# A change to a kernel

A Trainium2 kernel in raw Bass. Each change is traced through the code before it is run; then its result is given, and at the end why.

## The inputs

From the reference program:

~~~python
D_MODEL = 1024
BATCH = 1
SEQ = 512
DEPTH = 1
CTX_LEN = 256
GRID_W = 64
HEAD_DIM = 64
BRANCH_WIDTH = 512
N_BRANCH = 3
A_HEADS = 8
A_KV_HEADS = 2
WINDOW = 128
B_HEADS = 8
B_KV_HEADS = 2
C_HEADS = 4
C_DK = 128
C_DV = 128
CHUNK = 64
BLOCK = 128
D_FF = 2816
CONV_W = 3
ROPE_THETA = 10000.0
AXIS_ROPE_DIM = HEAD_DIM // 2
N_MOD = 6
EPS = 1e-6
NEG_BIG = -1e30
PROJ_SIZES = (A_HEADS * HEAD_DIM, A_KV_HEADS * HEAD_DIM, A_KV_HEADS * HEAD_DIM,
              B_HEADS * HEAD_DIM, B_KV_HEADS * HEAD_DIM, B_KV_HEADS * HEAD_DIM,
              C_HEADS * C_DK, C_HEADS * C_DK, C_HEADS * C_DK, C_HEADS * C_DV, C_HEADS * C_DV,
              N_BRANCH * D_MODEL)
PROJ_WIDTH = sum(PROJ_SIZES)
DEPTH_2 = 2
N_MEM = 256
ROPE_THETA_2 = 500000.0
Q_BLOCK = 128
MLA_HEADS = 8
MLA_NOPE = 64
MLA_ROPE = 32
MLA_V = 64
MLA_Q_LORA = 384
MLA_KV_LORA = 256
SGU_GROUPS = 4
SGU_GROUP_DIM = 64
SGU_WIDTH = SGU_GROUPS * SGU_GROUP_DIM
SGU_CHUNK = 128
DIFF_HEADS = 4
DIFF_QK_DIM = 32
def setup_inputs(seed=0):
    out = dict(first_inputs(seed))
    for name, value in second_inputs(seed + 1).items():
        if name != "x":
            out[name + "_2"] = value
    return out
def setup_inputs(seed=0):
    import zlib
    import numpy as np
    out = dict(_drawn_inputs(seed))
    spreads = {}
    factors = {'norm_mix': 4.802,
     'sink_a': 8.0,
     'qn_b': 8.0,
     'kn_b': 8.0,
     'gn_c': 6.491,
     'b_dw': 4.158,
     'mla_cq_g_2': 8.0,
     'mla_ckv_g_2': 4.38,
     'diff_lam_k1_2': 4.438,
     'diff_lam_k2_2': 3.819,
     'ffn_conv_b_2': 5.833,
     'sgu_norm_g_2': 3.589,
     'sgu_b_s_2': 3.56,
     'diff_sub_g_2': 2.933}
    for name, (base, spread) in spreads.items():
        noise = np.random.default_rng([zlib.crc32(name.encode()), seed]).standard_normal(out[name].shape)
        drawn = base * np.exp(spread * noise) if base else spread * noise
        out[name] = jnp.asarray(drawn.astype(out[name].dtype))
    for name, factor in factors.items():
        out[name] = (out[name] * factor).astype(out[name].dtype)
    return out
~~~

## The kernel

This version passes the check below. Parts that the changes do not touch are left out, as marked.

~~~python
from contextlib import ExitStack
import numpy as np
import concourse.bass as bass
from concourse import mybir
F32 = mybir.dt.float32
F32R = mybir.dt.float32r
I32 = mybir.dt.int32
ALU = mybir.AluOpType
ACT = mybir.ActivationFunctionType
AX = mybir.AxisListType
P = 128
D = 1024
KT = D // P
T = 512
TB = T // P
CT = 256
CB = CT // P
ALLT = CT + T
FF = 2816
FT = FF // P
HD = 64
# ... lines 22 to 31 left out
C_HEADS = 4
SLAB = 16
RING = 4
# ... lines 35 to 37 left out
SQUARES = 4
# ... lines 39 to 72 left out
B2_AT = {}
# ... lines 74 to 77 left out
    B2_AT[_name] = _at
# ... lines 79 to 92 left out
    at, places = 0, {}
# ... lines 94 to 110 left out
def build_program(nc, stream, xT_in, ctxT_in, memT_in, pos_in, const_in, axial_in, par1_in, par2_in, out):
    stack = ExitStack()
    with stack:
# ... lines 114 to 123 left out
        def same_place(name, of, shape, dt, at=0):
            return nc.alloc_sbuf_tensor_at(own_name(name), shape, dt, offset=place[of] + at)
# ... lines 126 to 144 left out
        xT = sb("xT", [P, KT, T])
        hT = sb("hT", [P, KT, T])
        h_lo = same_place("h_lo", "hT", [P, KT, T], F32R)
        h_hi = sb("h_hi", [P, KT, T], F32R)
# ... lines 149 to 160 left out
        class Signal:
            def __init__(self, role, count, shares=None):
                role = shares or role
                if role not in roles:
                    roles[role] = stack.enter_context(nc.semaphore(role))
                self.sem, self.start = roles[role], used_here.get(role, 0)
                used_here[role] = self.start + count
            def at(self, n):
                return n + self.start
# ... lines 170 to 212 left out
            def round_to(self, act, slab, last):
                while self.rounded <= min(slab, last - 1):
                    self.round(act, self.rounded)
                    self.rounded += 1
            def round_second(self, act, slab):
                if self.rounded == slab and slab < self.limit:
                    self.round(act, slab, free=True)
                    self.rounded += 1
# ... lines 221 to 224 left out
            def halve_to(self, dve, slab, last):
                while self.halved <= min(slab, last - 1):
                    self.halve(dve, self.halved)
                    self.halved += 1
# ... lines 229 to 297 left out
        ws = Stream()
        ws.limit, ws.rounded, ws.halved = RING_SLABS, WHOLE_SLABS, WHOLE_SLABS
        def stage(name, tensor=None, scalar=None, vector=None, gpsimd=None, sync=None):
# ... lines 301 to 324 left out
        def keep_busy(pe, times, b):
            for _ in range(times):
                nc.tensor.matmul(bank[:, b, 0:P], con("ident"), con("ident"), start=True, stop=True)
        class Split:
            def __init__(self, hi, lo, whole=None):
                self.whole, self.hi, self.lo, self.ready, self.waited, self.base, self.by_turns = whole, hi, lo, None, 0, 0, None
# ... lines 331 to 426 left out
                return tiles[0][2]["at"] // SLAB
# ... lines 428 to 476 left out
            def gpsimd(pool):
                if norm:
                    norm.gpsimd(pool)
                if pool_also:
                    pool_also(pool)
# ... lines 482 to 486 left out
        def weights_still(at, kts, x, cols=slice(None), first=0):
# ... lines 488 to 618 left out
            def gpsimd(self, pool):
                for k in range(1, 2 * self.halved, 2):
                    j = self.jobs[0]
                    pool.wait_ge(self.upper_ready.sem, self.upper_ready.at(k + 1))
                    nc.gpsimd.tensor_tensor(j["end"][2](k), j["out"](k), j["end"][1](k).bitcast(F32), ALU.subtract)\
                        .then_inc(self.lower_by_pool.sem, 1)
                for n, j in enumerate(self.jobs):
                    if j["end"] and j["end"][0] == "times":
                        for k in range(j["tiles"]):
                            pool.wait_ge(self.normed.sem, self.normed.at(self.starts[n] + k + 1))
                            nc.gpsimd.tensor_tensor(j["out"](k), j["end"][1](k), j["src"](k), ALU.mult)
# ... lines 630 to 670 left out
            def sum(self, pe, n):
                if n == KT - 2:
                    pe.wait_ge(self.first_out.sem, self.first_out.at(1))
                    pe.wait_ge(self.squares_added.sem, self.squares_added.at(KT - 2))
                    nc.tensor.matmul(bank[:, 0, :], con("ones"), self.square_place(0), start=True, stop=False)
                if n == KT - 1:
                    pe.wait_ge(self.square_ready.sem, self.square_ready.at(KT))
                    nc.tensor.matmul(bank[:, 0, :], con("ones"), self.square_place(KT - 1), start=False, stop=True)\
                        .then_inc(self.square_summed.sem, 1)
# ... lines 680 to 693 left out
            def next_rms(self, act):
                if self.to is not None:
                    return
                act.wait_ge(self.next_square_summed.sem, self.next_square_summed.at(KT))
                root_of_mean(act, self.next_scale, bank[:, 1, :]).then_inc(self.next_scale_ready.sem, 1)
# ... lines 699 to 709 left out
            def next_squares(self, act):
                if self.to is not None:
                    return
                for n in range(KT):
                    self.wait_added(act, n)
                    if n >= SQUARES:
                        act.wait_ge(self.next_square_summed.sem, self.next_square_summed.at(n - SQUARES + 1))
                    nc.scalar.activation(self.squares[:, n % SQUARES, :], xT[:, n, :], ACT.Square)\
                        .then_inc(self.next_square_ready.sem, 1)
            def read_first(self, dve):
                dve.wait_ge(self.square_ready.sem, self.square_ready.at(1))
                nc.vector.tensor_copy(self.raw[:, 0, :], bank[:, 0, :]).then_inc(self.first_out.sem, 1)
# ... lines 722 to 734 left out
            def gpsimd(self, pool):
                for n in self.pool_tiles:
                    pool.wait_ge(self.normed.sem, self.normed.at(n + 1))
                    nc.gpsimd.tensor_tensor(xT[:, n, :], xT[:, n, :], self.raw[:, n, :], ALU.add)\
                        .then_inc(self.added_by_pool.sem, 1)
# ... lines 740 to 749 left out
            def vector(dve):
                for n, (raw, _, cos, sin, _) in enumerate(jobs):
                    if n >= 2:
                        dve.wait_ge(roped.sem, roped.at(n - 1))
                    nc.vector.tensor_tensor(work[:, n % 2, :], raw, cos, ALU.mult)
                    dve.wait_ge(rotated.sem, rotated.at(n + 1))
                    nc.vector.tensor_tensor(work[:, 2 + n % 2, :], bank[:, n % 4, :], sin, ALU.mult)\
                        .then_inc(by_sin.sem, 1)
            def gpsimd(pool):
                for n in range(n_jobs):
                    pool.wait_ge(by_sin.sem, by_sin.at(n + 1))
                    nc.gpsimd.tensor_tensor(jobs[n][4], work[:, n % 2, :], work[:, 2 + n % 2, :], ALU.add)\
                        .then_inc(roped.sem, 1)
# ... lines 763 to 909 left out
            def gpsimd(pool):
                for u in range(N):
                    pool.wait_ge(inverse_ready.sem, inverse_ready.at(u + 1))
                    p = probs[:, u % 2, 0:MEM]
                    nc.gpsimd.tensor_tensor(p, p, stat[:, u % 2, 2, 0:1].to_broadcast([P, MEM]), ALU.mult).then_inc(probs_ready.sem, 1)
            stage(name, tensor=tensor, scalar=scalar, vector=vector, gpsimd=gpsimd)
        class Beside:
            def __init__(self, tiles, upto, turns, rounds, table=None, spare=None):
                self.tiles, self.upto, self.turns, self.rounds = tiles, upto, turns, rounds
                self.table, self.spare = table, spare
                self.blocks, self.read = 0, 0
                self.tile_done = Signal("tile_done", len(tiles))
                self.tile_read = Signal("out_by_act", len(tiles))
                self.turned = Signal("rotated", len(turns))
                self.by_sin = Signal("by_sin", len(turns))
# ... lines 925 to 932 left out
                    last = ws.mm(pe, self.tiles[m]["at"] + k, 1, bank[:, 7, :], (h_hi[:, k, :], h_lo[:, k, :]), True, k == 0, k == KT - 1)
# ... lines 934 to 941 left out
            def scalar(self, act, u):
                while self.read < self.upto[u] // KT:
                    tile = self.tiles[self.read]
                    act.wait_ge(self.tile_done.sem, self.tile_done.at(self.read + 1))
                    nc.scalar.activation(tile["out"], bank[:, 7, :], ACT.Copy, scale=tile["scale"]).then_inc(self.tile_read.sem, 1)
                    self.read += 1
                if u in self.rounds:
                    ws.round_to(act, self.rounds[u], ws.limit)
            def sines(self, dve, u):
                if u in self.turns:
                    m = self.turns.index(u)
                    dve.wait_ge(self.turned.sem, self.turned.at(m + 1))
                    nc.vector.tensor_tensor(self.spare, bank[:, 7, :], self.table[:, 1, :], ALU.mult).then_inc(self.by_sin.sem, 1)
            def vector(self, dve, u):
                if u - 1 in self.turns:
                    out = self.tiles[self.turns.index(u - 1)]["out"]
                    nc.vector.tensor_tensor(out, out, self.table[:, 0, :], ALU.mult)
                    dve.drain()
                    nc.vector.tensor_tensor(out, out, self.spare, ALU.add)
                if u in self.rounds:
                    ws.halve_to(dve, self.rounds[u], ws.limit)
        def paired_attention(name, pairs, unit_of, read_out, work, beside, sink=None):
# ... lines 964 to 983 left out
            def tensor(pe):
# ... lines 985 to 992 left out
                def transposes(u, b):
# ... lines 994 to 1008 left out
                    last.then_inc(turned[b].sem, 1)
# ... lines 1010 to 1038 left out
            def scalar(act):
                def exps(u):
                    w = units[u]["width"]
                    if u >= 2:
                        b = len(groups(u - 2)) - 1
                        act.wait_ge(turned[b].sem, turned[b].at(thirds[u - 1] if b == 2 else u - 1))
# ... lines 1045 to 1052 left out
                for u in range(N):
                    if u + 1 < N:
                        exps(u + 1)
                    _, first, end = groups(u)[1]
                    act.wait_ge(turned[1].sem, turned[1].at(u + 1))
# ... lines 1058 to 1060 left out
            def vector(dve):
# ... lines 1062 to 1075 left out
                def copy(u, b):
                    if b < len(groups(u)):
                        _, first, end = groups(u)[b]
                        dve.wait_ge(turned[b].sem, turned[b].at(thirds[u + 1] if b == 2 else u + 1))
                        nc.vector.tensor_copy(probsT[:, u % 2, first * P:end * P], bank[:, 4, 0:(end - first) * P]).then_inc(probs_out[b].sem, 1)
# ... lines 1081 to 1102 left out
            def gpsimd(pool):
                for u in range(N):
                    pool.wait_ge(inverse_ready.sem, inverse_ready.at(u + 1))
                    for g in range(2):
                        p = probs[:, u % 2, g, 0:units[u]["keys"] * P]
                        nc.gpsimd.tensor_tensor(p, p, stat[:, u % 2, 2, g:g + 1].to_broadcast([P, p.shape[1]]), ALU.mult)\
                            .then_inc(probs_ready.sem, 1)
            stage(name, tensor=tensor, scalar=scalar, vector=vector, gpsimd=gpsimd)
        def two_attentions(name, latent, dq, dk, dv, read_latent, read_diff, work, neg_lam):
# ... lines 1112 to 1119 left out
            turned = [Signal(f"turned{g}", N) for g in range(2)]
# ... lines 1121 to 1135 left out
            def tensor(pe):
# ... lines 1137 to 1150 left out
                def transposes(u):
                    for g in range(2):
# ... lines 1153 to 1160 left out
                        last.then_inc(turned[g].sem, 1)
# ... lines 1162 to 1203 left out
            def scalar(act):
                def exps(u):
                    for g in range(2):
                        act.wait_ge(max_ready.sem, max_ready.at(2 * u + g + 1))
                        if u >= 2:
                            act.wait_ge(turned[g].sem, turned[g].at(u - 1))
# ... lines 1210 to 1219 left out
                def copy(u):
                    act.wait_ge(turned[0].sem, turned[0].at(u + 1))
# ... lines 1222 to 1234 left out
            def vector(dve):
# ... lines 1236 to 1256 left out
                def copy(u):
                    dve.wait_ge(turned[1].sem, turned[1].at(u + 1))
# ... lines 1259 to 1284 left out
            def gpsimd(pool):
                for u in range(N):
                    pool.wait_ge(inverse_ready.sem, inverse_ready.at(u + 1))
                    for g in range(2):
                        p = probs[:, u % 2, g, :]
# ... lines 1290 to 1296 stand in the diff
            center_ready = Signal("center_ready", FT)
# ... lines 1298 to 1304 stand in the diff
                for n in range(FT):
                    if n == rest and between:
                        between()
                    if split:
                        split(eng, first_slab + n + SLABS_AHEAD, ws.limit)
                    body(n, n)
            places = x.hi.shape[1]
            rounded = Signal("operand_rounded", FT)
            split = Signal("operand_split", FT)
            used = Signal("operand_used", FT)
            sum_done = post.sum_done if post else Signal("tile_done", KT)
            def down(pe):
# ... lines 1317 to 1322 left out
                pe.wait_ge(split.sem, split.at(EARLY))
# ... lines 1324 to 1333 left out
                for k in range(EARLY, FT - 2):
                    pe.wait_ge(split.sem, split.at(k + 1))
                    for n in range(KT):
                        product(k, n)
                pe.wait_ge(split.sem, split.at(FT))
# ... lines 1339 to 1348 left out
            def tensor(pe):
                def products(n, j):
                    out_ap = pair(j)
                    pe.wait_ge(slab_split, ws.count(first_slab, n) - WHOLE_SLABS)
# ... lines 1353 to 1362 left out
                    last.then_inc(pair_done.sem, 1)
                def two_pairs():
                    ws.first_two(pe, first_slab)
                    pe.wait_ge(banks_free.sem, banks_free.at(2))
                    def part_of(n, k):
# ... lines 1368 to 1373 left out
                        if k == KT - 1 and n % 2:
                            last.then_inc(pair_done.sem, 1)
# ... lines 1376 to 1381 left out
                    for n in range(4):
                        for k in range(TOGETHER, KT):
# ... lines 1384 to 1393 stand in the diff
            def scalar(act):
                def upper(k):
                    act.wait_ge(gated_ready.sem, gated_ready.at(k + 3))
                    if k < EARLY:
                        out = early[:, k, :]
# ... lines 1399 to 1402 left out
                    nc.scalar.activation(out, x.whole[:, k, :], ACT.Copy).then_inc(rounded.sem, 1)
                def first_uppers():
# ... lines 1405 to 1411 stand in the diff
                        col = n + s * FT
                        last = nc.scalar.activation(work[:, j % 2, s, :], out_ap[s], ACT.Identity,
                                                    bias=conv_b(col), scale=conv_w(2 * FT + col))
                    last.then_inc(center_ready.sem, 1)
                    act.wait_ge(banks_free.sem, banks_free.at(n + (1 + per_turn)))
                    s = 0 if on_first else 1
                    nc.scalar.activation(work[:, j % 2, s, :], work[:, j % 2, s, :], func).then_inc(acted.sem, 1)
# ... lines 1419 to 1426 stand in the diff
                    if EARLY <= k + 2 < FT:
                        upper(k + 2)
                    ws.round_to(act, (at_down + k * KT) // SLAB + SLABS_AHEAD, ws.limit)
                outs(act, "act")
                if post:
# ... lines 1432 to 1434 left out
                    ws.round_second(act, (at_down + FT * KT) // SLAB + 1)
# ... lines 1436 to 1438 left out
            def vector(dve):
                nc.vector.memset(small[:, 255:256], 0.0).then_inc(banks_free.sem, per_turn)
                def lower(k):
                    dve.wait_ge(rounded.sem, rounded.at(k + 1))
                    hi = early[:, k, :] if k < EARLY else x.hi[:, k % places, :]
                    nc.vector.tensor_tensor(x.lo[:, k, :], x.whole[:, k, :], hi.bitcast(F32), ALU.subtract).then_inc(split.sem, 1)
                def first_lowers():
                    for k in range(EARLY):
                        lower(k)
                def taps(n, j):
                    dve.wait_ge(center_ready.sem, center_ready.at(n + 1))
                    out_ap = pair(j)
                    for lo, tap in ((1, 0), (0, 2)):
                        for s in range(2):
                            col = n + (s * FT + tap * 2 * FT)
                            w = work[:, j % 2, s, lo:lo + T - 1]
                            last = nc.vector.scalar_tensor_tensor(w, out_ap[s][:, 1 - lo:T - lo], conv_w(col), w,
                                                                  ALU.mult, ALU.add)
# ... lines 1457 to 1466 stand in the diff
                    ws.halve_to(dve, (at_down + k * KT) // SLAB + SLABS_AHEAD, ws.limit)
                outs(dve, "dve")
                if post:
                    if not post.left:
                        post.read_first(dve)
                    for n in range(KT):
                        post.add_square(dve, n)
                    if post.left:
                        ws.halve_to(dve, (at_down + FT * KT) // SLAB + 1, ws.limit)
                    else:
                        post.vector(dve, (at_down + FT * KT) // SLAB + 1)
            def gpsimd(pool):
                def gate(n, j):
# ... lines 1480 to 1486 stand in the diff
                    post.gpsimd(pool)
            def outs(eng, which):
                for n, (engine, read_out) in enumerate(read_outs):
                    if engine == which:
                        eng.wait_ge(sum_done.sem, sum_done.at(n + 1))
                        read_out(eng, bank[:, n, :])
            def feed(sp):
                if sync:
                    ws.feed(sp, first_slab + FT + RING - 1)
# ... lines 1496 to 1501 left out
        def project(name, at, x, post):
            rounded = Signal("operand_rounded", KT)
            x.ready = Signal("operand_split", KT)
            def tensor(pe):
                keep_busy(pe, 12, 7)
                for n in range(KT):
# ... lines 1508 to 1510 left out
                    if n >= 2:
# ... lines 1512 to 1518 stand in the diff
                    nc.scalar.activation(x.hi[:, k, :], x.whole[:, k, :], ACT.Copy).then_inc(rounded.sem, 1)
                for n in range(KT):
# ... lines 1521 to 1529 stand in the diff
                    dve.wait_ge(rounded.sem, rounded.at(k + 1))
                    nc.vector.tensor_tensor(x.lo[:, k, :], x.whole[:, k, :], x.hi[:, k, :].bitcast(F32), ALU.subtract)\
# ... lines 1532 to 1542 stand in the diff
            first_k, first_v, first_q = at_k // SLAB, at_v // SLAB, AT_QUERY // SLAB
            AHEAD = (4, 5, 6, 7, 0, 1, 2, 3)
# ... lines 1545 to 1547 left out
            mem_squares = hT[:, 0:4, :].rearrange("p k (e n) -> p (k e) n", e=2)
            mem_scale = hT[:, 4, 0:MEM]
            rounded = Signal("operand_rounded", KT)
            x.ready = Signal("operand_split", KT)
# ... lines 1552 to 1568 left out
            def tensor(pe):
# ... lines 1570 to 1590 left out
                def next_sums(which):
                    for n in which:
                        if n == 0:
                            pe.wait_ge(post.scale_ready.sem, post.scale_ready.at(1))
                        pe.wait_ge(post.next_square_ready.sem, post.next_square_ready.at(n + 1))
                        nc.tensor.matmul(bank[:, 0, :], con("ones"), post.squares[:, n % SQUARES, :], start=n == 0, stop=n == KT - 1)\
                            .then_inc(post.next_square_summed.sem, 1)
# ... lines 1598 to 1654 left out
            def scalar(act):
                def leave(n):
                    nc.scalar.activation(post.raw[:, n, :], bank[:, n, :], ACT.Copy).then_inc(y_left.sem, 1)
# ... lines 1658 to 1664 left out
                def next_squares(which):
                    for n in which:
                        act.wait_ge(added.sem, added.at(n + 1))
                        if n >= SQUARES:
                            act.wait_ge(post.next_square_summed.sem, post.next_square_summed.at(n - SQUARES + 1))
                        nc.scalar.activation(post.squares[:, n % SQUARES, :], xT[:, AHEAD[n], :], ACT.Square)\
                            .then_inc(post.next_square_ready.sem, 1)
                def round_h(which):
                    for k in which:
                        act.wait_ge(h_normed.sem, h_normed.at(k + 1))
                        nc.scalar.activation(h_hi[:, k, :], hT[:, k, :], ACT.Copy).then_inc(h_rounded.sem, 1)
# ... lines 1676 to 1682 left out
                for g in range(2):
                    nc.scalar.activation(post.squares[:, 2 + g, :], x.whole[:, REST + g, :], ACT.Square).then_inc(sub_squared.sem, 1)
# ... lines 1685 to 1736 left out
            def vector(dve):
                def new_x(n):
# ... lines 1739 to 1743 left out
                    nc.vector.tensor_tensor(xT[:, t, :], xT[:, t, :], post.raw[:, t, :], ALU.add).then_inc(added.sem, 1)
# ... lines 1745 to 1752 left out
                def lower(k):
                    dve.wait_ge(rounded.sem, rounded.at(k + 1))
                    nc.vector.tensor_tensor(x.lo[:, k, :], x.whole[:, k, :], x.hi[:, k, :].bitcast(F32), ALU.subtract)\
                        .then_inc(x.ready.sem, 1)
# ... lines 1757 to 1785 left out
                dve.wait_ge(post.scale_ready.sem, post.scale_ready.at(1))
# ... lines 1787 to 1806 left out
        def scan_branch(keys, gates, q, v, y, work):
# ... lines 1808 to 1829 left out
            def split(ap, m):
# ... lines 1831 to 2187 left out
        with ExitStack() as s:
# ... lines 2189 to 2280 left out
            norm = Norms([
                dict(src=lambda k: xT[:, k, :], tiles=KT, cols=T, ones=con("ones"), inv=1.0 / D,
                     gain=lambda k: gain_x[:, k, 0:1], out=lambda k: hT[:, k, :],
                     end=("split", split_hi, split_lo, lambda k: mod[:, k, 0:1])),
                dict(src=lambda k: ctxT[:, k, :], tiles=KT, cols=CT, ones=con("ones"), inv=1.0 / D,
                     gain=lambda k: gain_x[:, k, 1:2], out=lambda k: hcT[:, k, :],
                     end=("split", lambda k: hc_hi[:, k, :], lambda k: hc_lo[:, k, :], lambda k: mod[:, k, 1:2]))],
                squares, x_scales, load_context, loaded=(1, ctx_in), splits=[(h, 0), (hc, KT)], given=True)
# ... lines 2289 to 2310 left out
        def load_x(sp):
            sp.dma_start(axial[:, :, :], axial_in).then_inc(axial_loaded.sem, 16)
            ws.feed(sp, FRONT + 5)
            sp.dma_start(xT[:, :, :], xT_in).then_inc(x_again.sem, 16)
        with ExitStack() as here:
# ... lines 2316 to 2318 left out
            with ExitStack() as f:
                cg = same_place("cg", "gates", [P, C_HEADS, T], F32)
                work = same_place("ropeB", "gates", [P, 2, T], F32, C_HEADS * T * 4)
                squares = tmp("squaresB", [P, 6, T], f)
# ... lines 2323 to 2374 left out
                turns = [(kA[:, CT:ALLT], 4)] + [(qkB[:, n, :], None) for n in range(4)] + [(kB[:, CT:ALLT], None)]
# ... lines 2376 to 2439 left out
        with ExitStack() as here:
# ... lines 2441 to 2539 left out
            def angles(dve, n):
                two_pi = 2 * np.pi
                parts, left = [], two_pi
# ... lines 2543 to 2571 left out
            merged_parts = Split(h_hi, same_place("merged_lo", "merged", [P, KT, T], F32R), merged)
            linear("out", [("dve", T, weights_still(B1_AT["out"] + n * KT, KT, merged_parts), residual(n)) for n in range(KT)],
                   banks=7, operands=[merged_parts], sync=load_positions,
# ... lines 2575 to 2581 stand in the diff
                    work = tmp(f"conv{which}", [P, 3, 2, T], here)
# ... lines 2583 to 2592 stand in the diff
            squares = tmp("squaresF", [P, SQUARES, T], here)
            scales = tmp("scalesF", [P, 2, T], here)
            up_down("1", B1_AT, ACT.Silu, False, col(par1, PAR1["conv_w"]), col(par1, PAR1["conv_b"]),
                    lambda h: Norms([dict(src=lambda k: xT[:, k, :], tiles=KT, cols=T, ones=con("ones"), inv=1.0 / D,
                                          gain=lambda k: gain_f[:, k:k + 1], out=lambda k: hT[:, k, :],
                                          end=("split", split_hi, split_lo, lambda k: mod[:, 3 * KT + k, 0:1]))],
                                    squares, scales, splits=[(h, 0)]),
                    lambda n: ("dve", lambda dve, ps: nc.vector.scalar_tensor_tensor(
                        xT[:, n, :], ps, mod[:, 5 * KT + n, 0:1], xT[:, n, :], ALU.mult, ALU.add)))
# ... lines 2602 to 2607 left out
        mix = tmp("mix", [P, KT, T], phase)
        mix_lo = same_place("mix_lo", "mix", [P, KT, T], F32R)
        raw = tmp("raw", [P, KT, T], phase)
        squares2 = tmp("squares2", [P, SQUARES, T], phase)
        scales2 = tmp("scales2", [P, 2, T], phase)
        def p2(name, n=1, at=0):
            return par2[:, PAR2[name] + at:PAR2[name] + at + n]
        def one_norm(name, src, gain, out, tiles=KT, cols=T, ones="ones", width=D, end=None):
            return dict(src=src, tiles=tiles, cols=cols, ones=con(ones), inv=1.0 / width, gain=gain, out=out, end=end)
        class Lead:
            def __init__(self, gain, squares, scales, post=None, final_gain=None, at_end=None):
                self.gain, self.squares, self.post, self.final_gain, self.at_end = gain, squares, post, final_gain, at_end
                self.scale, self.first_scale = scales[:, 0, :], squares(0, 1)
                self.sums = 1 if post else 2
                self.normed = Signal("normed", KT if post else 0)
                self.added = Signal("added_by_dve", KT if post else 0)
                self.upper_ready = Signal("upper_ready", KT)
                self.lower_ready = Signal("lower_ready", KT)
                self.square_ready = Signal("square_ready", self.sums * KT)
                self.squares_added = Signal("squares_added", self.sums)
                self.square_summed = Signal("square_summed", 1)
                self.first_root = Signal("next_scale_ready", 1 if final_gain else 0)
                self.product_ready = Signal("sum_read", 1 if final_gain else 0)
                self.root_ready = Signal("scaled", 1 if final_gain else 0)
                self.scale_ready = Signal("scale_ready", 1)
                self.turned = Signal("rotated", 1)
                self.column_ready = Signal("sum_read_by_act", 1)
            def scalar(self, act):
                for k in range(KT):
                    if self.post:
                        act.wait_ge(self.added.sem, self.added.at(k + 1))
                    nc.scalar.activation(h_hi[:, k, :], xT[:, k, :], ACT.Identity, scale=self.gain(k)).then_inc(self.upper_ready.sem, 1)
                    nc.scalar.activation(self.squares(0, k), xT[:, k, :], ACT.Square).then_inc(self.square_ready.sem, 1)
                    if self.final_gain:
                        nc.scalar.activation(self.squares(1, k), xT[:, k, :], ACT.Square, scale=self.final_gain(k))\
                            .then_inc(self.square_ready.sem, 1)
            def vector(self, dve, halves):
# ... lines 2645 to 2651 left out
                def add(k):
                    dve.wait_ge(self.normed.sem, self.normed.at(k + 1))
                    nc.vector.tensor_tensor(xT[:, k, :], xT[:, k, :], post.raw[:, k, :], ALU.add).then_inc(self.added.sem, 1)
                def lower(k):
                    dve.wait_ge(self.upper_ready.sem, self.upper_ready.at(k + 1))
                    nc.vector.scalar_tensor_tensor(h_lo[:, k, :], xT[:, k, :], self.gain(k), h_hi[:, k, :].bitcast(F32),
                                                   ALU.mult, ALU.subtract).then_inc(self.lower_ready.sem, 1)
                def total(k):
                    for m in range(self.sums):
                        dve.wait_ge(self.square_ready.sem, self.square_ready.at(self.sums * k + m + 1))
# ... lines 2662 to 2686 left out
                if self.final_gain:
# ... lines 2688 to 2692 left out
                    nc.vector.tensor_tensor(self.scale, self.scale, self.first_scale, ALU.mult).then_inc(self.scale_ready.sem, 1)
                halves[1]()
                dve.wait_ge(self.scale_ready.sem, self.scale_ready.at(1))
            def sum(self, pe):
                for m in range(self.sums):
                    pe.wait_ge(self.squares_added.sem, self.squares_added.at(m + 1))
                    last = nc.tensor.matmul(bank[:, 6 + m, :], con("ones"), self.squares(m, 0), start=True, stop=True)
                last.then_inc(self.square_summed.sem, 1)
            def root(self, act):
                act.wait_ge(self.square_summed.sem, self.square_summed.at(1))
                if self.final_gain:
                    root_of_mean(act, self.first_scale, bank[:, 6, :]).then_inc(self.first_root.sem, 1)
                    act.wait_ge(self.product_ready.sem, self.product_ready.at(1))
                    root_of_mean(act, self.scale, self.scale).then_inc(self.root_ready.sem, 1)
                else:
                    root_of_mean(act, self.scale, bank[:, 6, :]).then_inc(self.scale_ready.sem, 1)
            def turn(self, pe):
                pe.wait_ge(self.scale_ready.sem, self.scale_ready.at(1))
                for tb in range(TB):
                    last = nc.tensor.matmul(bank[:, 7, tb:tb + 1], self.scale[:, tb * P:(tb + 1) * P], con("ident", 1), start=True, stop=True)
                last.then_inc(self.turned.sem, 1)
            def columns(self, act, dst):
                act.wait_ge(self.turned.sem, self.turned.at(1))
                nc.scalar.activation(dst, bank[:, 7, 0:TB], ACT.Copy).then_inc(self.column_ready.sem, 1)
            def times_final(self, dve, k):
                nc.vector.scalar_tensor_tensor(xT[:, k, :], xT[:, k, :], self.final_gain(k), self.first_scale, ALU.mult, ALU.mult)
        def layer_body(l, post_before):
# ... lines 2720 to 2722 left out
            def load_params(sp):
# ... lines 2724 to 2727 left out
            with ExitStack() as here:
# ... lines 2729 to 2734 left out
                with ExitStack() as s:
# ... lines 2736 to 2744 left out
                    if l == 0:
                        lead = Lead(lambda k: both_gains[:, k:k + 1], lambda m, k: (raw if m else q)[:, k, :], scales2,
                                    final_gain=lambda k: p1("norm_final", 1, k))
                    else:
                        lead = Lead(lambda k: p2("mix_pre", 1, k), lambda m, k: q[:, k, :], scales2, post=post_before)
# ... lines 2750 to 2817 left out
                    def rope_one(dve, n):
                        _, raw_ap, _, _, cos, sin = ropes[n]
                        dve.wait_ge(turned_by.sem, turned_by.at(n + 1))
                        nc.vector.tensor_tensor(mix[:, 3 + n % 2, :], bank[:, 6 + n % 2, :], sin, ALU.mult).then_inc(by_sin.sem, 1)
# ... lines 2822 to 2900 left out
                    def columns_wait(dve):
                        dve.wait_ge(lead.column_ready.sem, lead.column_ready.at(1))
# ... lines 2903 to 2964 left out
                with ExitStack() as a:
# ... lines 2966 to 2968 left out
                    units = [dict(scores=[(q[:, 2 * t + g, tb * P:(tb + 1) * P], k[:, 2 * t + g, :]) for g in range(2)],
                                  values=[[v[:, j, t, g * 64:(g + 1) * 64] for g in range(2)] for j in range(TB)])
# ... lines 2971 to 2978 stand in the diff
                def issue(self, sp):
                    sp.dma_start(self.dst, memT_in).then_inc(self.loaded.sem, 16)
            with ExitStack() as here:
# ... lines 2982 to 2984 left out
                mem_lo = same_place("mem_lo", "memT", [P, KT, MEM], F32R)
                mem_hi = tmp("mem_hi", [P, KT, MEM], here, F32R)
                mix_and_memory(Split(h_hi, mix_lo, mix), PostNorm(lambda n: p2("mix_post", 1, n), raw, squares2, scales2, by_pool=False),
                               memT, mem_hi, mem_lo, lambda j: k[:, j, :],
                               lambda half, tb: v[:, tb, 2 * half:2 * half + 2, :].rearrange("p h n -> p (h n)"),
# ... lines 2990 to 3003 stand in the diff
            ws.base, ws.fed, ws.begun, ws.rounded, ws.halved = ws.base + slabs, ws.fed - slabs, 0, ws.rounded - slabs, ws.halved - slabs
# ... lines 3005 to 3009 left out
    def put(name, a, at=0):
# ... lines 3011 to 3063 left out
def weight_stream(w):
    blocks = []
    def still(m, cols, tiles=None):
# ... lines 3067 to 3082 left out
    pair = [np.r_[g * HD:(g + 1) * HD, (g + 4) * HD:(g + 5) * HD] for g in range(4)]
    still(w_in, tiles(12, 1536))
    moving(w_in[:, 3072:3584], 4)
    for at in (0, 768):
# ... lines 3087 to 3136 left out
def host_layout(w):
# ... lines 3138 to 3141 left out
    par1 = table(PAR1, PAR1_W, dict(
# ... lines 3143 to 3145 left out
        conv_w=conv_cols(w["w_dw"][0]), conv_b=cols(w["b_dw"][0]), norm_final=cols(w["norm_final"]),
        sink=rows(w["sink_a"][0])))
    par2 = []
    for l in range(LAYERS):
        lam_init = 0.8 - 0.6 * np.exp(-0.3 * l)
        par2.append(table(PAR2, PAR2_W, dict(
# ... lines 3152 to 3154 left out
            ffn_pre=cols(w["ffn_pre_g_2"][l]), ffn_post=cols(w["ffn_post_g_2"][l]),
            conv_w=conv_cols(w["ffn_conv_w_2"][l]), conv_b=cols(w["ffn_conv_b_2"][l]),
# ... lines 3157 to 3175 left out
~~~

## The check

Each version is built for the chip and then run in the instruction-level simulator with its race detector on. The run must end, and the outputs must be finite and agree with the reference within bounds. A version can fail by a data race, a semaphore race, a deadlock, NaN or inf, wrong values, a read of memory that it has not written, or a refusal by the build. The simulator fills memory that was never written with NaN and refuses most reads of bytes that still belong to an earlier tile. The race detector takes semaphore waits and drains, with what follows from them, as order. Queue order serves between TensorE's matmuls and transposes, except in the row-tile case below; on another engine it does not order a compute instruction's write after an earlier compute instruction's read, whatever the distance. It also counts as data races, when nothing orders them, two engines on one PSUM bank and 32-partition quadrant, reads included; two matmuls from different row tiles of one tiling mode into one bank and quadrant; and two Pool instructions in which different Q7 cores both read or both write the same 16 partitions, the cores being counted from each operand's start partition. A wait on an engine's compute instruction covers its earlier compute instructions. Most reads of SBUF or PSUM bytes last written under another tensor's name are refused, padding included.

## Change 1, to the kernel above

~~~diff
--- before.py
+++ after.py
@@ -1290,7 +1290,7 @@
                         nc.gpsimd.tensor_tensor(p, p, stat[:, u % 2, 2, g:g + 1].to_broadcast([P, T]), ALU.mult)\
                             .then_inc(probs_ready.sem, 1)
             stage(name, tensor=tensor, scalar=scalar, vector=vector, gpsimd=gpsimd)
-        def ffn(name, at, h, conv_w, conv_b, func, on_first, gated, work, norm, at_down, x, early, read_outs=(), post=None, sync=None):
+        def ffn(name, at, h, conv_w, conv_b, func, on_first, gated, work, norm, at_down, x, early, read_outs=(), post=None, sync=None, lead=None):
             EARLY = 2
             per_turn, rest = RING, RING + FT % RING
             pair_done = Signal("pair_done", FT)
@@ -1298,7 +1298,10 @@
             banks_free = Signal("banks_free", FT + per_turn)
             acted = Signal("acted", FT)
             gated_ready = Signal("gated", FT + 2)
+            pair_scaled = Signal("pair_scaled", FT) if lead else pair_done
             first_slab = at // SLAB
+            if lead:
+                h.ready, h.waited = lead.lower_ready, 0
             def pair(j):
                 return [bank[:, 2 * (j % 4) + s, :] for s in range(2)]
             def loop(eng, body, split=None, between=None):
@@ -1384,10 +1387,17 @@
                             first = part_of(n, k)
                             if n == 2 and k == TOGETHER:
                                 first.then_inc(slab_begun, 1)
-                norm.sums(pe, range(1))
-                keep_busy(pe, 10 if norm.given else 16, 5)
+                if lead:
+                    keep_busy(pe, 10, 3)
+                else:
+                    norm.sums(pe, range(1))
+                    keep_busy(pe, 16, 5)
                 two_pairs()
+                if lead:
+                    lead.sum(pe)
                 for j in range(2, FT):
+                    if lead and j == 3:
+                        pe.wait_ge(lead.scale_ready.sem, lead.scale_ready.at(1))
                     products(j, j)
                 ws.begun += FT - 2
                 down(pe)
@@ -1405,7 +1415,7 @@
                     for k in range(EARLY):
                         upper(k)
                 def centers(n, j):
-                    act.wait_ge(pair_done.sem, pair_done.at(n + 1))
+                    act.wait_ge(pair_scaled.sem, pair_scaled.at(n + 1))
                     act.wait_ge(gated_ready.sem, gated_ready.at(n + 1))
                     out_ap = pair(j)
                     for s in range(2):
@@ -1419,8 +1429,15 @@
                 if not post:
                     logs_with_exps(act)
                 ws.round_to(act, first_slab, ws.limit)
-                norm.halfway_scalar = lambda act: ws.round_second(act, first_slab + 1)
-                norm.scalar(act)
+                if lead:
+                    ws.round_second(act, first_slab + 1)
+                    lead.scalar(act)
+                    ws.round_to(act, first_slab + 2, ws.limit)
+                    lead.root(act)
+                    ws.round_to(act, first_slab + 3, ws.limit)
+                else:
+                    norm.halfway_scalar = lambda act: ws.round_second(act, first_slab + 1)
+                    norm.scalar(act)
                 loop(act, centers, ws.round_to, first_uppers)
                 logs_with_exps(act)
                 for k in range(FT):
@@ -1457,10 +1474,26 @@
                         if tap == 0:
                             dve.drain()
                     last.then_inc(banks_free.sem, 1)
+                def scale_pair(n):
+                    dve.wait_ge(pair_done.sem, pair_done.at(n + 1))
+                    for out_ap in pair(n):
+                        last = nc.vector.tensor_tensor(out_ap, out_ap, lead.scale, ALU.mult)
+                    last.then_inc(pair_scaled.sem, 1)
+                def scaled_taps(n, j):
+                    if n >= 2:
+                        scale_pair(n)
+                    taps(n, j)
                 ws.halve_to(dve, first_slab, ws.limit)
-                norm.halfway_vector = lambda dve: ws.halve_to(dve, first_slab + 1, ws.limit)
-                norm.vector(dve)
-                loop(dve, taps, ws.halve_to, first_lowers)
+                if lead:
+                    ws.halve_to(dve, first_slab + 1, ws.limit)
+                    lead.vector(dve, [lambda: ws.halve_to(dve, first_slab + 2, ws.limit), lambda: None])
+                    scale_pair(0)
+                    scale_pair(1)
+                    ws.halve_to(dve, first_slab + 3, ws.limit)
+                else:
+                    norm.halfway_vector = lambda dve: ws.halve_to(dve, first_slab + 1, ws.limit)
+                    norm.vector(dve)
+                loop(dve, scaled_taps if lead else taps, ws.halve_to, first_lowers)
                 for k in range(FT):
                     if EARLY <= k + 2 < FT:
                         lower(k + 2)
@@ -1480,7 +1513,8 @@
                     pool.wait_ge(acted.sem, acted.at(n + 1))
                     nc.gpsimd.tensor_tensor(gated(n), work[:, j % 2, 0, :], work[:, j % 2, 1, :], ALU.mult)\
                         .then_inc(gated_ready.sem, 1)
-                norm.gpsimd(pool)
+                if not lead:
+                    norm.gpsimd(pool)
                 nc.gpsimd.memset(small[:, 254:255], 0.0).then_inc(gated_ready.sem, 2)
                 loop(pool, gate)
                 if post and not post.left:
@@ -1512,7 +1546,6 @@
                         post.sum(pe, n - 2)
                 post.sum(pe, KT - 2)
                 post.sum(pe, KT - 1)
-                post.next_sums(pe)
             def scalar(act):
                 ws.round_to(act, at // SLAB, ws.limit)
                 for k in range(KT):
@@ -1521,9 +1554,6 @@
                     ws.round_to(act, (at + n * KT + KT - 1) // SLAB + SLABS_AHEAD, ws.limit)
                     post.square(act, n)
                 post.rms(act)
-                ws.round_second(act, (at + KT * KT) // SLAB + 1)
-                post.next_squares(act)
-                post.next_rms(act)
             def vector(dve):
                 ws.halve_to(dve, at // SLAB, ws.limit)
                 for k in range(KT):
@@ -1532,11 +1562,8 @@
                         .then_inc(x.ready.sem, 1)
                 for n in range(KT):
                     ws.halve_to(dve, (at + n * KT + KT - 1) // SLAB + SLABS_AHEAD, ws.limit)
-                    if n == 0:
-                        post.read_first(dve)
                     post.add_square(dve, n)
-                post.vector(dve, (at + KT * KT) // SLAB + 1)
-            stage(name, tensor=tensor, scalar=scalar, vector=vector, gpsimd=post.gpsimd)
+            stage(name, tensor=tensor, scalar=scalar, vector=vector)
         def mix_and_memory(x, post, memT, mem_hi, mem_lo, k_out, v_out, h_gain, sub_gain, sync):
             TILES, REST = 4, KT - 2
             at, at_k, at_v = B2_AT["mix"], B2_AT["mk"], B2_AT["mv"]
@@ -2575,7 +2602,7 @@
                    also={("dve", 0): mod_end, ("dve", 2): lambda dve: angles(dve, 0), ("dve", 4): lambda dve: angles(dve, 1),
                          ("act", 6): sines}, pe_also={0: lambda pe: mod_reduce(pe, MOD_GROUPS - 1)})
         branches.close()
-        def up_down(which, at, func, on_first, conv_w, conv_b, norm_of, down_out=None, post=None, work=None, sync=None, early_of=None):
+        def up_down(which, at, func, on_first, conv_w, conv_b, norm_of, down_out=None, post=None, work=None, sync=None, early_of=None, lead_of=None):
             with ExitStack() as here:
                 gated = tmp(f"gated{which}", [P, FT, T], here)
                 if work is None:
@@ -2583,10 +2610,10 @@
                 h = Split(h_hi, h_lo)
                 ffn(f"up_down{which}", at["up"], h, conv_w, conv_b, func, on_first,
                     lambda n: gated[:, bass.ds(n, 1), :].rearrange("p o n -> p (o n)") if not isinstance(n, int)
-                    else gated[:, n, :], work, norm_of(h), at["down"], Split(h_hi, same_place(f"gated_lo{which}", f"gated{which}", [P, FT, T], F32R),
+                    else gated[:, n, :], work, norm_of and norm_of(h), at["down"], Split(h_hi, same_place(f"gated_lo{which}", f"gated{which}", [P, FT, T], F32R),
                                                            gated), same_place(f"early{which}", early_of or f"conv{which}",
                                                                                [P, 2, T], F32R, 4 * T * 4),
-                    [down_out(n) for n in range(KT)] if down_out else (), post and post(), sync)
+                    [down_out(n) for n in range(KT)] if down_out else (), post and post(), sync, lead_of and lead_of(gated))
         def col(table, start):
             return lambda n: table[:, bass.ds(n + start, 1)] if not isinstance(n, int) else table[:, n + start:n + start + 1]
         with ExitStack() as here:
@@ -2971,8 +2998,6 @@
                              for t in range(4) for tb in range(TB)]
                     two_attentions("attention", units, dq, dk, dv, lambda t: mix[:, t, :], lambda n: mix[:, 6 + n, :],
                                    (two(raw, 0), two(h_spare, 0), stat, two(raw, 4), h_spare[:, 4:8, :], diff_stat), neg_lam)
-            def post(gain):
-                return PostNorm(lambda n: p2(gain, 1, n), raw, squares2, scales2)
             class Memory:
                 def __init__(self, dst):
                     self.loaded, self.dst = Signal("memory_loaded", 16), dst
@@ -2990,14 +3015,14 @@
                                lambda t: p2("mem_pre", 1, t), gain_sub, Memory(memT[:, :, :]))
                 memory_attention("memory", raw, k, v, (mem_hi, mem_lo), mix,
                                  (squares2, tmp("probsT3", [P, 2, MEM], here), tmp("stat3", [P, 2, 3, 1], here)))
-            project("mem_out", B2_AT["mo"], Split(h_hi, mix_lo, mix), post("mem_post"))
+            memory_post = PostNorm(lambda n: p2("mem_post", 1, n), raw, squares2, scales2, left=4)
+            project("mem_out", B2_AT["mo"], Split(h_hi, mix_lo, mix), memory_post)
             up_down("2", B2_AT, ACT.Gelu_apprx_tanh, True, col(par2, PAR2["conv_w"]), col(par2, PAR2["conv_b"]),
-                    lambda h: Norms([one_norm("x", lambda t: xT[:, t, :], lambda t: p2("ffn_pre", 1, t), lambda t: hT[:, t, :],
-                                              end=("split", split_hi, split_lo, None))], squares2, scales2, splits=[(h, 0)],
-                                    given=True),
+                    None,
                     post=lambda: ends.append(PostNorm(lambda n: post_gain[:, n:n + 1], raw, squares2, scales2, to=out if last else None,
                                                       left=0 if last else 4)) or ends[-1],
-                    sync=None if last else load_params, work=mix[:, 0:4, :].rearrange("p (u s) n -> p u s n", u=2), early_of="mix")
+                    sync=None if last else load_params, work=mix[:, 0:4, :].rearrange("p (u s) n -> p u s n", u=2), early_of="mix",
+                    lead_of=lambda gated: Lead(lambda t: p2("ffn_pre", 1, t), lambda m, t: gated[:, KT + t, :], scales2, post=memory_post))
         slabs, ends = RING_SLABS, [None]
         for l in range(LAYERS):
             assert ws.begun == slabs
~~~

### Trace

1. The diff, in order.
- `ffn` gains `lead`. `pair_scaled` is a new signal of FT = 22, or aliases `pair_done`. `h.ready` becomes `lead.lower_ready`.
- PE: with a lead, ten filler matmuls go into bank 3, `lead.sum` writes bank 6 after `two_pairs`, and a wait on `lead.scale_ready` stands before product 3.
- ACT: `centers` waits on `pair_scaled`. `lead.scalar` and `lead.root` stand between slab roundings.
- DVE: `scale_pair` multiplies each PSUM pair by `lead.scale`. `lead.vector` replaces `norm.vector`.
- Pool: `norm.gpsimd` is skipped.
- `project`: `next_sums`, `next_squares`, `next_rms`, `read_first`, `post.vector` and `post.gpsimd` go.
- `up_down` gains `lead_of`, evaluated as the last argument of `ffn`.
- `layer_body`: `memory_post` has `left=4`. The Lead takes its squares from `gated[:, KT + t, :]`.

2. Is the in-place product legal? `nc.vector.tensor_tensor(out_ap, out_ap, lead.scale, ALU.mult)` has one PSUM input, one fp32 SBUF input and a fp32 PSUM output. The Trainium skill's PSUM page allows VectorE one PSUM tensor input and 4-byte writes. Legal.

3. Are the readers of the scaled pair ordered? `last.then_inc(pair_scaled.sem, 1)` follows both halves. `centers(n)` waits for `pair_scaled.at(n + 1)`, and `taps(n)` waits for `center_ready.at(n + 1)`, raised by ACT afterwards. For n = 0, 2 and 21 the chain is product, scale, center, tap, so DVE's reread of its own write is covered through ACT. Closed.

4. Do the banks collide? `pair(j)` gives banks 2(j%4) and the next. Pairs 0 and 1 use banks 0 to 3, product 2 uses banks 4 and 5, and product 3 uses banks 6 and 7. `lead.sum` has `self.sums` = 1, so only bank 6 is written. ACT's root reads bank 6 and then raises `scale_ready`, for which PE waits before j = 3. PE issues product 2 after waiting for `squares_added`, which implies the squares of the updated xT. If the post norm still holds banks 4 to 7, those reads come before the adds, hence before that wait. Which banks `left=4` keeps is in omitted lines. Nothing printed collides.

5. Do the squares fit? `gated` has 22 tiles, and KT + t reaches 15. `first_scale` is tile 9, unused as a scale without `final_gain`. Tile 8 of `gated` is first gated at n = 8, long after product 3's wait, which follows the sum. Closed.

6. Does `project` lose a needed increment? `post.sum` at n = 6 waits for `first_out.at(1)`, and the removed `read_first` supplied it. The passing `ffn` also skips `read_first` when `post.left` is 4, so another place must raise it for such a post. `square` is in omitted lines, so the printed text neither proves nor excludes that place. The removed Pool adds are taken up by `Lead.vector`'s `add(k)`, whose raw values are normed in an omitted part.

7. Does slab conversion form a cycle? ACT does `lead.scalar` (waits for `added` 1 to 8), then rounds `first_slab + 2`, then the root. DVE halves `first_slab + 2` through `halves[0]`. If that call came before an add, a cycle would close. Its position is omitted. `halves[1]` is empty and `scale_ready` is waited for afterwards. No cycle is visible here.

8. What values do the Lead's semaphores take? `Signal` does `self.start = used_here.get(role, 0)` and then `used_here[role] = self.start + count`, and `at(n)` returns `n + self.start`. The start is fixed by construction order, so signals of one role in one stage must be incremented in the order they were constructed.
In the call, Python evaluates `norm_of and norm_of(h)` first, then `post and post()`, then `lead_of and lead_of(gated)`. Before the change the Norms came first both in construction and in time. Now the trailing PostNorm is constructed before the Lead, while the Lead runs at the front of the stage.

9. Do the two share roles? Lead registers "square_ready" (8), "squares_added" (1), "square_summed" (1) and "scale_ready" (1). PostNorm has fields `square_ready`, `squares_added`, `square_summed` and `scale_ready`. Its constructor is omitted. Lead's field names equal the role names for these, and it borrows "next_scale_ready", which is also a PostNorm field. Shared role names are therefore the natural reading, though not printed.

10. The run under that reading. The trailing post takes `square_ready` start 0, count 8, so the Lead's start is 8. ACT's `lead.scalar` raises the semaphore from 0 to 8. DVE's `total(1)` waits for `square_ready.at(2)` = 10. The tenth increment belongs to the trailing `post.square`, after the down products. Those need PE past `lead.sum`, which needs `squares_added` from the blocked DVE. The same holds for `scale_ready`: if the post owns value 1, PE before j = 3 waits for 2 while `lead.root` gives only 1. Each wait depends on work behind it.

11. Could an earlier stage hide this? Leftover counts would have to be outside `used_here`. `start` covers what was used before, and post and Lead are constructed back to back with no stage between. In layer 1's opening stage the Lead takes `post_before`, constructed before the previous stage, so the passing code never puts a Lead behind a post that runs later in the same stage.

12. Lead also reserves "rotated" and "sum_read_by_act", one each, though `turn` and `columns` are never called here. This matters only if counts run on into later stages.

13. Weighing. Product scaling, bank order and the square places close. The strongest fault is the reversed construction order of step 8: it would stop DVE at its first square wait on every schedule, before any race or value matters. It rests on unseen role names in PostNorm. The forecast is a deadlock, with a real remainder for a pass.

Verdict before the run: it deadlocks (chance of passing: 40 in 100).

### Result

The version deadlocked.

~~~text
DeadlockException: Deadlock detected!
simulate(): machine quiescent with 22 timeline(s) still parked — deadlock:
  core 0 I-14203: parked on SemWait { wait: SyncWait { sync_type: semaphore, id: 201, ant_name: Some("squares_added"), wait_mode: sem_ge_imm, wait_value: Some(21), wait_reg: None }, receive_overhead_ns: 29 }
  core 0 I-15780: parked on SemWait { wait: SyncWait { sync_type: semaphore, id: 110, ant_name: Some("slab_begun"), wait_mode: sem_ge_imm, wait_value: Some(111), wait_reg: None }, receive_overhead_ns: 0 }
  core 0 I-15874: parked on SemWait { wait: SyncWait { sync_type: semaphore, id: 137, ant_name: Some("square_summed"), wait_mode: sem_ge_imm, wait_value: Some(33), wait_reg: None }, receive_overhead_ns: 8 }
  core 0 I-16234: parked on SemWait { wait: SyncWait { sync_type: semaphore, id: 136, ant_name: Some("square_ready"), wait_mode: sem_ge_imm, wait_value: Some(73), wait_reg: None }, receive_overhead_ns: 11 }
  core 0 I-16585: parked on SemWait { wait: SyncWait { sync_type: semaphore, id: 197, ant_name: Some("acted"), wait_mode: sem_ge_imm, wait_value: Some(23), wait_reg: None }, receive_overhead_ns: 35 }
[cut]
~~~

## Trying a fix

Step 8 found the fault. Lead waits include the trailing post's unspent counts: PE likely waits in `lead.sum` for `squares_added` 21, ACT in `lead.root` for `square_summed` 33, DVE in `total(1)` for `square_ready` 73. Lead must be constructed first; step 12's two reservations belong only where `turn` and `columns` run.

~~~diff
--- before.py
+++ after.py
@@ -2609,4 +2609,5 @@
                     work = tmp(f"conv{which}", [P, 3, 2, T], here)
                 h = Split(h_hi, h_lo)
+                lead = lead_of and lead_of(gated)
                 ffn(f"up_down{which}", at["up"], h, conv_w, conv_b, func, on_first,
                     lambda n: gated[:, bass.ds(n, 1), :].rearrange("p o n -> p (o n)") if not isinstance(n, int)
@@ -2614,5 +2615,5 @@
                                                            gated), same_place(f"early{which}", early_of or f"conv{which}",
                                                                                [P, 2, T], F32R, 4 * T * 4),
-                    [down_out(n) for n in range(KT)] if down_out else (), post and post(), sync, lead_of and lead_of(gated))
+                    [down_out(n) for n in range(KT)] if down_out else (), post and post(), sync, lead)
         def col(table, start):
             return lambda n: table[:, bass.ds(n + start, 1)] if not isinstance(n, int) else table[:, n + start:n + start + 1]
@@ -2658,6 +2659,4 @@
                 self.root_ready = Signal("scaled", 1 if final_gain else 0)
                 self.scale_ready = Signal("scale_ready", 1)
-                self.turned = Signal("rotated", 1)
-                self.column_ready = Signal("sum_read_by_act", 1)
             def scalar(self, act):
                 for k in range(KT):
@@ -2773,6 +2772,8 @@
                         lead = Lead(lambda k: both_gains[:, k:k + 1], lambda m, k: (raw if m else q)[:, k, :], scales2,
                                     final_gain=lambda k: p1("norm_final", 1, k))
+                        lead.turned, lead.column_ready = Signal("rotated", 1), Signal("sum_read_by_act", 1)
                     else:
                         lead = Lead(lambda k: p2("mix_pre", 1, k), lambda m, k: q[:, k, :], scales2, post=post_before)
+                        lead.turned, lead.column_ready = Signal("rotated", 1), Signal("sum_read_by_act", 1)
                     h.ready = lead.lower_ready
                     in_scale = tmp("in_scale", [P, TB], s)
~~~

With the Lead constructed first, its squares, sum and root wait for counts that the front of the stage raises, and the trailing post follows with the later ones. The opening Leads reserve their turn signals right after construction, in the old order, so no unspent count of those two roles reaches layer 1. What the deadlock hid remains: reservations of a `left=4` post in `project`, or a race over banks or tiles in left-out lines. A pass is more likely than not. Chance of passing: 66 in 100.

The patched version passed the check.

The run confirms that the patched version ends with good values and no race; it was not run on a chip. The order of construction is cured: no wait is added, and the scaling, the Lead and its overlap stay. The hunks that move the "rotated" and "sum_read_by_act" reservations were not run alone, so they are not proven needed. The message does not name the parked engines, and PostNorm's role names stand in left-out lines.

## Why change 1 failed

The rule comes from `Signal`: among signals of one role, the order of construction must equal the order of the increments, and the value that a wait for a later signal of that role names, earlier reserved counts included, must be reached by work that does not depend on that wait, since that wait cannot pass before. Before the change `norm_of(h)` was evaluated ahead of `post()`, which is also the order in which they run.

A chip would hang too, since these are ordinary semaphore waits in the emitted program, and the Trainium skill's page on debugging hangs lists unsatisfiable waits as a cause.

The trace in hindsight. Step 8 decided it: "the trailing PostNorm is constructed before the Lead, while the Lead runs at the front of the stage". Steps 9 and 10 assumed PostNorm's role names, whose constructor is left out; the parked waits support that sharing. Step 10's 10 was relative to the stage; the message's absolute 73 would be that 10 on top of 63 counts reserved by earlier stages, if the post reserves 8 as step 10 assumed.

Steps 6 and 7 rested on left-out lines: who raises `first_out`, and where `halves[0]` is called. The patched version leaves both as they were and passes, so neither deadlocks it. Step 12 noticed the two unused reservations and left them open; the patched version makes them only for the opening Leads, so the pass does not tell whether they would have done harm.

To carry over. When a change adds or moves an object that reserves ranges of shared semaphores at construction, follow Python's argument evaluation order and compare it with the order in which the increments run. Check also that every reserved count is really incremented wherever a later signal of that role is waited for, or that the later signal's own increments make up for it ahead of that wait.
